# A change to a kernel

A Trainium2 kernel in raw Bass. Each change is traced through the code before it is run; then its result is given, and at the end why.

## The inputs

From the reference program:

~~~python
D_MODEL = 1024
BATCH = 1
SEQ = 1024
DEPTH = 2
SSM_WIDTH = D_MODEL // 2
SSM_GROUP = 16
SSM_GROUPS = SSM_WIDTH // SSM_GROUP
SSM_STATE = 64
DT_MIN = 1e-3
DT_MAX = 1e-1
N_HEADS = 8
QK_NOPE = 64
QK_ROPE = 32
QK_DIM = QK_NOPE + QK_ROPE
V_DIM = 64
Q_LORA = 256
KV_LORA = 128
ROPE_BASE = 10000.0
Q_BLOCK = 128
D_FF = -(-8 * D_MODEL // (3 * 256)) * 256
N_MOD = 6
EPS = 1e-6
IN_SIZES = (SSM_WIDTH, Q_LORA, KV_LORA, QK_ROPE, D_MODEL, D_MODEL)
IN_COLS = SSM_WIDTH + Q_LORA + KV_LORA + QK_ROPE + 2 * D_MODEL
kernel_name = "hybrid_s5_mla_adaln_trunk"
~~~

The reference program's inputs, by name, type and shape:

~~~text
x: float32 [1, 1024, 1024]
c: float32 [1, 1024]
positions: int32 [1, 1024]
w_ada: float32 [2, 1024, 6144]
b_ada: float32 [2, 6144]
norm1_g: float32 [2, 1024]
w_in: float32 [2, 1024, 2976]
ssm_a_re: float32 [2, 32, 64]
ssm_a_im: float32 [2, 32, 64]
ssm_log_dt: float32 [2, 32]
ssm_b_re: float32 [2, 32, 64, 16]
ssm_b_im: float32 [2, 32, 64, 16]
ssm_c_re: float32 [2, 32, 16, 64]
ssm_c_im: float32 [2, 32, 16, 64]
ssm_d: float32 [2, 512]
w_glu: float32 [2, 512, 512]
b_glu: float32 [2, 512]
w_a_out: float32 [2, 512, 1024]
q_norm_g: float32 [2, 256]
w_uq: float32 [2, 256, 768]
kv_norm_g: float32 [2, 128]
w_uk: float32 [2, 128, 512]
w_uv: float32 [2, 128, 512]
w_b_out: float32 [2, 512, 1024]
w_out: float32 [2, 1024, 1024]
norm2_g: float32 [2, 1024]
w_gate: float32 [2, 1024, 2816]
w_up: float32 [2, 1024, 2816]
w_down: float32 [2, 2816, 1024]
final_g: float32 [1024]
~~~

## The kernel

This version passes the check below. Parts that the changes do not touch are left out, as marked.

~~~python
from contextlib import ExitStack
import math
import numpy as np
import concourse.bass as bass
from concourse import mybir
from concourse.alu_op_type import AluOpType as ALU
ACT = mybir.ActivationFunctionType
F32 = mybir.dt.float32
F32R = mybir.dt.float32r
BF16 = mybir.dt.bfloat16
I32 = mybir.dt.int32
P = 128
EPS = 1e-6
QK_NOPE, QK_ROPE, V_DIM = 64, 32, 64
QK_DIM = QK_NOPE + QK_ROPE
MASKED = 1e30
TWO_PI_PARTS = (6.28125, 0.0019350051879882812, 3.0199159819567e-07)
ROUND = 12582912.0
MAX_ANGLE = 3.1415925
ROPE_ROWS = 6
CONSTS = 19
DVE_CONSTS = 7
# ... lines 23 to 26 left out
    def __init__(self, sem, per_layer, before=0):
        self.sem, self.per_layer, self.before = sem, per_layer, before
    def at(self, l, n):
        return l * self.per_layer + (n + self.before)
# ... lines 31 to 43 left out
def trunk(nc, x, c, positions, w_ada, b_ada, norm1_g, w_in, ssm_a_re, ssm_a_im, ssm_log_dt, ssm_b_re,
          ssm_b_im, ssm_c_re, ssm_c_im, ssm_d, w_glu, b_glu, w_a_out, q_norm_g, w_uq, kv_norm_g, w_uk,
          w_uv, w_b_out, w_out, norm2_g, w_gate, w_up, w_down, final_g, rope_const, out):
    DEPTH, D, _ = w_ada.shape
    SEQ = x.shape[1]
    KT = D // P
    TT = SEQ // P
    HALF = SEQ // 2
    SSM = w_glu.shape[1]
    G, N_STATE, M = ssm_b_re.shape[1:]
    CH = 8
    NC = SEQ // CH
    Q_LORA, KV_LORA = w_uq.shape[1], w_uk.shape[1]
    HEADS = w_uk.shape[2] // QK_NOPE
    PAIRS = HEADS // 2
    FT = w_gate.shape[2] // P
    CHUNKS = FT // 2
    SPLIT = (0, SSM, SSM + Q_LORA, SSM + Q_LORA + KV_LORA, SSM + Q_LORA + KV_LORA + QK_ROPE)
    assert (D, SEQ, SSM, G, N_STATE, M, Q_LORA, KV_LORA, HEADS) == (1024, 1024, 512, 32, 64, 16, 256, 128, 8)
    assert CH * M == P and FT % 2 == 0 and CHUNKS % 2 == 1
    U_U = 0
    U_GATE = 4
    U_CQ, U_CKV, U_KR = 20, 22, 23
    U_HEAD = 24
    U_GLU = 32
    U_MERGE = 34
    U_OUT = 42
    U_FFN = 50
    UNITS = U_FFN + 3 * FT
    assert UNITS % 2 == 0
    xs_dram = nc.dram_tensor("xs_scratch", (P, KT, SEQ), F32, kind="Internal").ap()
    gate_dram = nc.dram_tensor("gate_scratch", (2 * KT, P, SEQ), F32, kind="Internal").ap()
    u_dram = nc.dram_tensor("u_scratch", (P, G, CH, M), F32, kind="Internal").ap()
    ctx = ExitStack()
    with ctx:
# ... lines 79 to 81 left out
        def sb(name, shape, dt=F32):
            size = itemsize[dt] * int(np.prod(shape[1:]))
            t = nc.alloc_sbuf_tensor_at(name, list(shape), dt, offset=where[0])
            where[0] += (size + 31) // 32 * 32
            assert where[0] <= nc.sbuf_usable_end, (name, where[0])
            return t
# ... lines 88 to 118 left out
        K = 1024
        def place(kib):
            where[0] = zero + kib * K
# ... lines 122 to 146 left out
        t_ring = sb("t_ring", [P, 2, SEQ])
        rb = sb("rb", [P, SEQ])
        place(0)
        v_hi = sb("v_hi", [P, TT, P], F32R)
        v_lo = sb("v_lo", [P, TT, P], F32R)
        q_f = sb("q_f", [P, SEQ])
        place(32)
        q_hi = sb("q_hi", [P, 2, SEQ], F32R)
        q_lo = sb("q_lo", [P, 2, SEQ], F32R)
        probs = sb("probs", [P, 3, SEQ])
        pt_hi = sb("pt_hi", [P, 2, TT, 2 * P], F32R)
        pt_lo = sb("pt_lo", [P, 2, TT, 2 * P], F32R)
        assert where[0] <= zero + 96 * K
        place(96)
        o_hi = sb("o_hi", [P, PAIRS, SEQ], F32R)
        o_lo = sb("o_lo", [P, PAIRS, SEQ], F32R)
        place(0)
        yc = sb("yc", [P, CH, SSM])
        be = sb("be", [P, 2, 4, CH, M])
        m_v2 = sb("m_v2", [P, 2, 4, CH, M])
        m_1 = sb("m_1", [P, 2, 4, CH, M])
        m_2 = sb("m_2", [P, 2, 4, CH, M])
        m_tmp = sb("m_tmp", [P, 2, 4, CH, M])
        mt_1 = sb("mt_1", [P, 2, 4, P])
        mt_2 = sb("mt_2", [P, 2, 4, P])
# ... lines 172 to 235 left out
        ps = ctx.enter_context(nc.psum_tensor("ps", [P, 8, 512], F32))
        def pair(b, lo=0, hi=P):
            return ps[lo:hi, b:b + 2, :].rearrange("p a b -> p (a b)")
        credits = []
        def count(name, per_layer, before=0, credit=0):
            counter = Count(ctx.enter_context(nc.semaphore(name)), per_layer, before + credit)
            if credit:
                credits.append((counter, credit))
            return counter
        SLOT = 32 * (UNITS // 2)
# ... lines 246 to 299 left out
        k_hi_done = count("k_hi_done", 2 * PAIRS)
        k_ready = count("k_ready", 2 * PAIRS)
        q_mm = count("q_mm", 2 * PAIRS)
        q_rot = count("q_rot", 2 * PAIRS)
        q_hi_done = count("q_hi_done", 2 * PAIRS)
        q_ready = count("q_ready", 2 * PAIRS)
        s_mm = count("s_mm", 16 * PAIRS)
        s_max = count("s_max", 16 * PAIRS)
        p_exp = count("p_exp", 16 * PAIRS, credit=1)
        p_inv = count("p_inv", 16 * PAIRS)
        p_ready = count("p_ready", 16 * PAIRS)
        pt_mm = count("pt_mm", 32 * PAIRS)
        pt_hi_done = count("pt_hi_done", 32 * PAIRS)
        pt_ready = count("pt_ready", 32 * PAIRS, credit=1)
        pv_mm = count("pv_mm", 8 * PAIRS, credit=1)
        o_hi_done = count("o_hi_done", 4 * PAIRS)
        o_ready = count("o_ready", 4 * PAIRS, credit=1)
        s5_loaded = count("s5_loaded", 16 * 14)
        s5_pe = count("s5_pe", 9, credit=1)
        s5_dve = count("s5_dve", S5_DVE_STEPS)
        s5_act = count("s5_act", 3)
        mat_step = count("mat_step", 9 * 8, credit=1)
        ub_loaded = [count("ub0_loaded", 16 * 4), count("ub1_loaded", 16 * 4)]
        s5_tr = count("s5_tr", 3 * 8)
        s5_tr_ev = count("s5_tr_ev", 3 * 8, credit=1)
        toe_col_mm = count("toe_col_mm", 8)
        toe_col_done = count("toe_col_done", 8)
        toe_mm = count("toe_mm", 8, credit=2)
        toe_ready = count("toe_ready", 8, credit=1)
        v12_mm = count("v12_mm", 8)
        rot_step = count("rot_step", 18 * 8, credit=1)
        y_gelu = count("y_gelu", 8, credit=1)
        yt_mm = count("yt_mm", 8)
        yt_ev = count("yt_ev", 8)
# ... lines 334 to 357 left out
        def wait(eng, counter, l, n):
            eng.wait_ge(counter.sem, counter.at(l, n))
        def apart(eng):
            eng.sem_inc(waited.sem, 1)
        abar_powers = powers[:, :, 0, :, :]
        def raw_slot(n):
            return raw[:, n % 2, :]
        def unit_ready(eng, l, n, q=0):
            eng.wait_ge(w_lo_done.sem, w_lo_done.at(l, n + 1) + 2 * q)
        def plain(view):
            return [(lambda t: t, view)]
        def head_pieces(parity_cols):
            def dst(a, b):
                return lambda t: t[:, 0:2 * P].rearrange("p (k n) -> p k n", k=2)[:, :, a:b]
            def src(a, b):
                return lambda t: t[:, 0:2 * QK_DIM].rearrange("p (k n) -> p k n", k=2)[:, :, a:b]
            return [(dst(0, 96), src(0, 96)), (dst(96, 112), src(80, 96)), (dst(112, 128), src(64, 80)),
                    (lambda t: t[:, 256:384], lambda t: t[:, 192:320])]
        PLAIN = [(lambda t: t, lambda t: t)]
        HEAD = head_pieces(None)
        def kr_pieces():
            def src(a, b):
                return lambda t: t[:, 0:KT * QK_ROPE].rearrange("p (k n) -> p k n", k=KT)[:, :, a:b]
            def dst(a, b):
                return lambda t: t.rearrange("p (k n) -> p k n", k=KT)[:, :, a:b]
            return [(dst(0, 32), src(0, 32)), (dst(32, 64), src(0, 32)),
                    (dst(64, 80), src(16, 32)), (dst(80, 96), src(0, 16)),
                    (dst(96, 112), src(16, 32)), (dst(112, 128), src(0, 16))]
        KR = kr_pieces()
        def split_hi(act, l, n, q=0, pieces=PLAIN):
            s = n % 2
            act.wait_ge(raw_loaded[s].sem, raw_loaded[s].at(l, 32 * (n // 2 + 1)) + 32 * q)
            act.wait_ge(unit_used.sem, unit_used.at(l, max(n - 1, 0)) + 2 * q)
            for dst, src in pieces:
                last = act.activation(dst(whi[:, s, :]), src(raw[:, s, :]), ACT.Copy)
            last.then_inc(w_hi_done.sem, 1)
        def split_lo(pool, l, n, q=0, pieces=PLAIN):
            s = n % 2
            pool.wait_ge(w_hi_done.sem, w_hi_done.at(l, n + 1) + 2 * q)
            for dst, src in pieces:
                last = pool.tensor_tensor(dst(wlo[:, s, :]), src(raw[:, s, :]), dst(whi[:, s, :].bitcast(F32)),
                                          ALU.subtract)
            last.then_inc(w_lo_done.sem, 1)
        def load_unit(sp, l, n, parts, q=0):
            s = n % 2
            sp.wait_ge(w_lo_done.sem, w_lo_done.at(l, max(n - 1, 0)) + 2 * q)
            assert len(parts) == 2
            for dst, src in parts:
                sp.dma_start(dst, src).then_inc(raw_loaded[s].sem, 16)
        def products(pe, outs, w_h, w_l, xs, first, last):
            for o, (x_h, _) in zip(outs, xs):
                pe.matmul(o, w_h, x_h, start=first, stop=False)
            for o, (_, x_l) in zip(outs, xs):
                pe.matmul(o, w_h, x_l, start=False, stop=False)
            return [pe.matmul(o, w_l, x_h, start=False, stop=last) for o, (x_h, _) in zip(outs, xs)]
        def halves(hi, lo, k):
            return [(hi[:, k, t * HALF:(t + 1) * HALF], lo[:, k, t * HALF:(t + 1) * HALF]) for t in range(2)]
        def tile_products(pe, s, bank, hi, lo, kts, n_cols=P, col=0, first=True, last=True):
            kts = list(kts)
            view_h = whi[:, s, :].rearrange("p (k n) -> p k n", n=n_cols)
            view_l = wlo[:, s, :].rearrange("p (k n) -> p k n", n=n_cols)
            for wk, xk in kts:
                end = products(pe, [ps[:, bank, :], ps[:, bank + 1, :]], view_h[:, wk, col:col + P],
                               view_l[:, wk, col:col + P], halves(hi, lo, xk),
                               first and wk == kts[0][0], last and wk == kts[-1][0])
            return end
        block = ctx.enter_context(nc.Block())
        @block.sync
        def _(sp):
# ... lines 427 to 437 left out
            sp.dma_start(pos_i[:, :], positions[0].rearrange("(o n) -> o n", o=1).broadcast_to([P, SEQ]))\
                .then_inc(const_loaded.sem, 16)
            sp.dma_start(posq_i[:, :], positions[0].rearrange("(t p) -> p t", p=P), allow_slow_non_contiguous=True).then_inc(const_loaded.sem, 16)
            def load_ada(l, m, k, at_l, number):
                s = k % 2
                if number is not None:
                    sp.wait_ge(ada_used.sem, number)
                    apart(sp)
                sp.dma_start(ada_raw[:, s, :], w_ada[l][k * P:(k + 1) * P, m]).then_inc(ada_loaded[s].sem, 16)
# ... lines 447 to 454 left out
                def u_unit(n):
                    src = w_in_l[2 * n * P:(2 * n + 2) * P, 0:SSM]
                    return [(raw[:, n % 2, k * SSM:(k + 1) * SSM], src[k * P:(k + 1) * P, :]) for k in range(2)]
                def tile_unit(n, w, col, kts=KT):
                    src = w[:, col].rearrange("(k p) n -> p k n", p=P)
                    dst = raw[:, n % 2, 0:kts * P].rearrange("p (k n) -> p k n", k=kts)
                    h = kts // 2
                    return [(dst[:, 0:h, :], src[:, 0:h, :]), (dst[:, h:kts, :], src[:, h:kts, :])]
# ... lines 463 to 541 left out
                def ffn_unit(n, w, col):
                    return tile_unit(n, w[l], col)
                def down_unit(n, rows, d):
                    src = w_down[l][rows, d * 4 * P:(d + 1) * 4 * P].rearrange("(k p) n -> k p n", p=P)
                    return [(raw[:, n % 2, k * 4 * P:(k + 1) * 4 * P], src[k]) for k in range(2)]
# ... lines 547 to 570 left out
        def _(pool):
# ... lines 572 to 575 left out
            def add_squares(l, occ, k):
                n = (KT - 1) * occ + k
                wait(pool, sq_ready, l, KT * occ + k + 1)
                if k > 1:
                    wait(pool, sq_added, l, n - 1)
                pool.tensor_tensor(sq_sum[:, :], t_ring[:, 0, :] if k == 1 else sq_sum[:, :], t_ring[:, k % 2, :],
                                   ALU.add).then_inc(sq_added.sem, 1)
            for k in range(1, KT):
                add_squares(0, 0, k)
            with pool.Fori(0, DEPTH) as l:
                for n in range(U_GATE):
                    split_lo(pool, l, n)
                apart(pool)
                with pool.Fori(0, 4) as i:
                    for j in range(4):
                        split_lo(pool, l, U_GATE + j, 2 * i)
                for n in (U_CQ, U_CQ + 1, U_CKV):
                    split_lo(pool, l, n)
                split_lo(pool, l, U_KR, 0, KR)
                apart(pool)
                with pool.Fori(0, PAIRS) as i:
                    for j in range(2):
                        split_lo(pool, l, U_HEAD + j, i, HEAD)
                split_lo(pool, l, U_GLU)
                split_lo(pool, l, U_GLU + 1)
                wait(pool, s5_dve, l, S5_DVE_STEPS)
                apart(pool)
                with pool.Fori(0, 4) as i:
                    for j in range(2):
                        pool.wait_ge(toe_mm.sem, toe_mm.at(l, j - 1) + 2 * i)
                        grp = bass.ds((i * 2 + j) * 4, 4)
                        step = [9 * j]
                        def by_powers(v, powers):
                            return v[:, grp, powers].unsqueeze(3).broadcast_to([P, 4, CH, M])
                        def by_channels(v):
                            return v[:, grp, :].unsqueeze(2).broadcast_to([P, 4, CH, M])
                        def combine(dst, p_a, v_a, p_b, v_b, powers, op):
                            pool.wait_ge(mat_step.sem, mat_step.at(l, step[0]) + 18 * i)
                            pool.tensor_tensor(m_tmp[:, 0], by_powers(p_a, powers), by_channels(v_a), ALU.mult)\
                                .then_inc(mat_step.sem, 1)
                            pool.tensor_tensor(m_tmp[:, 1], by_powers(p_b, powers), by_channels(v_b), ALU.mult)\
                                .then_inc(mat_step.sem, 1)
                            pool.wait_ge(mat_step.sem, mat_step.at(l, step[0] + 2) + 18 * i)
                            pool.tensor_tensor(dst, m_tmp[:, 0], m_tmp[:, 1], op).then_inc(mat_step.sem, 1)
                            step[0] += 3
# ... lines 621 to 647 left out
        def _(pe):
# ... lines 649 to 662 left out
            def mod_products():
                for n in range(KT):
                    last = pe.matmul(ps[:, 7, n:n + 1], ada_acc[:, n * P:(n + 1) * P], ones_col[:, :],
                                     start=True, stop=True)
                last.then_inc(mod_mm.sem, 1)
            def mean_squares(l, occ):
                wait(pe, sq_added, l, (KT - 1) * (occ + 1))
                for t in range(TT):
                    last = pe.matmul(ps[:, 6, t:t + 1], sq_sum[:, t * P:(t + 1) * P], mean_col[:, :],
                                     start=True, stop=True)
                last.then_inc(sq_mm.sem, 1)
            def norm_scale(l, occ):
                wait(pe, rstd_ready, l, occ + 1)
                for t in range(TT):
                    last = pe.matmul(ps[:, 4 + t // 4, (t % 4) * P:(t % 4 + 1) * P],
                                     rstd[:, 0, t:t + 1].broadcast_to([P, P]), ident[:, 0:P], start=True, stop=True)
                last.then_inc(rb_mm.sem, 1)
# ... lines 680 to 683 left out
            with pe.Fori(0, DEPTH) as l:
# ... lines 685 to 739 left out
                def queries(s, bank):
                    w_h, w_l = whi[:, s, :], wlo[:, s, :]
                    for k in range(2):
                        end = products(pe, [ps[:, bank, :], ps[:, bank + 1, :]], w_h[:, k * P:(k + 1) * P],
                                       w_l[:, k * P:(k + 1) * P], halves(latn_hi, latn_lo, k), k == 0, k == 1)
                    end[1].then_inc(q_mm.sem, 1)
                def even_queries(i, ahead):
                    unit_ready(pe, l, U_HEAD + 2 * ahead, i)
                    if ahead:
                        pe.wait_ge(p_exp.sem, p_exp.at(l, 15) + 16 * i)
                    queries(even, 0)
                def both_keys(i, ahead):
                    if ahead:
                        pe.wait_ge(p_exp.sem, p_exp.at(l, 16) + 16 * i)
                    for t in range(2):
                        last = products(pe, [ps[:, 2 + t, :]], whi[:, even, 256:384], wlo[:, even, 256:384],
                                        [halves(latn_hi, latn_lo, 2)[t]], True, True)[0]
                    last.then_inc(k_mm.sem, 1)
                def attention_pair(i, last_pair):
                    def scores(g):
                        head = g // 8
                        q = slice((g % 8) * P, (g % 8 + 1) * P)
                        b = 2 * (g % 2)
                        if g >= 2:
                            pe.wait_ge(p_exp.sem, p_exp.at(l, g - 1) + 16 * i)
                        for t in range(2):
                            kk = slice(t * HALF, (t + 1) * HALF)
                            first = pe.matmul(ps[:, b + t, :], q_hi[:, head, q], k_hi[:, head, kk], start=True, stop=False)
                            if t == 0 and g in (0, 3):
                                first.then_inc(unit_used.sem, 1)
                            pe.matmul(ps[:, b + t, :], q_hi[:, head, q], k_lo[:, head, kk], start=False, stop=False)
                            last = pe.matmul(ps[:, b + t, :], q_lo[:, head, q], k_hi[:, head, kk], start=False, stop=True)
                        last.then_inc(s_mm.sem, 1)
                    def transposes(g):
                        pe.wait_ge(p_ready.sem, p_ready.at(l, g + 1) + 16 * i)
                        for t in range(2):
                            if g:
                                pe.wait_ge(pt_ready.sem, pt_ready.at(l, 2 * g - 1 + t) + 32 * i)
                            for k in range(4):
                                kt = 4 * t + k
                                last = pe.transpose(ps[:, 4 + t, k * P:(k + 1) * P], probs[:, g % 3, kt * P:(kt + 1) * P],
                                                    ident[:, 0:P])
                            last.then_inc(pt_mm.sem, 1)
                    def outputs(n, part):
                        m = n // 2
                        if part == 0:
                            if n % 2 == 0 and m >= 2:
                                pe.wait_ge(o_ready.sem, o_ready.at(l, m - 1) + 4 * i)
                            pe.wait_ge(pt_ready.sem, pt_ready.at(l, 4 * (n + 1)) + 32 * i)
                        out_ = ps[:, 6 + m % 2, (n % 2) * 2 * P:(n % 2 + 1) * 2 * P]
                        for k in range(4 * part, 4 * part + 4):
                            last = products(pe, [out_], v_hi[:, k, :], v_lo[:, k, :],
                                            [(pt_hi[:, n % 2, k, :], pt_lo[:, n % 2, k, :])],
                                            k == 0, k == TT - 1)[0]
                        if part:
                            last.then_inc(pv_mm.sem, 1)
                    def values():
                        unit_ready(pe, l, U_HEAD + 1, i)
                        pe.wait_ge(pt_ready.sem, pt_ready.at(l, 0) + 32 * i)
                        for t in range(TT):
                            tok = slice(t * P, (t + 1) * P)
                            bank = ps[:, 4 + t // 4, (t % 4) * P:(t % 4 + 1) * P]
                            pe.matmul(bank, latn_hi[:, 2, tok], whi[:, odd, 256:384], start=True, stop=False)
                            pe.matmul(bank, latn_hi[:, 2, tok], wlo[:, odd, 256:384], start=False, stop=False)
                            last = pe.matmul(bank, latn_lo[:, 2, tok], whi[:, odd, 256:384], start=False, stop=True)
                            if t % 4 == 3:
                                last.then_inc(v_mm.sem, 1)
                    for g in range(20):
                        if 2 <= g <= 17:
                            if g == 2:
                                pe.wait_ge(v_ready.sem, v_ready.at(l, 2) + 2 * i)
# ... lines 811 to 956 left out
                def down_products(buf, n, q, c_static, c_reg, last_chunk):
                    pe.wait_ge(hid_ready.sem, hid_ready.at(l, 2 * c_static + 2) + c_reg * 2)
                    for d in range(2):
                        unit_ready(pe, l, n + d, q)
                        for nn in range(4):
                            t = 4 * d + nn
                            b = 2 * (t % 2)
                            if t < 2:
                                pe.wait_ge(up_done.sem, up_done.at(l, 2 * c_static + (2 if last_chunk else 3)) + c_reg * 2)
                                pe.wait_ge(dn_ev.sem, dn_ev.at(l, 8 * (c_static - 1) + 7 + t) + c_reg * 8)
                            else:
# ... lines 968 to 970 left out
                            for k in range(2):
                                col = k * 4 * P + nn * P
                                end = products(pe, [ps[:, b, :], ps[:, b + 1, :]], whi[:, s, col:col + P],
                                               wlo[:, s, col:col + P], halves(xs_h, xs_l, k), k == 0, k == 1)
                            end[1].then_inc((dn_mm if nn < 3 else unit_used).sem, 1)
                wait(pe, rb_ready, l, 2)
                wait(pe, mod_ready, l, 6)
# ... lines 978 to 1007 left out
        def _(act):
            def copy(dst, src):
                return act.activation(dst, src, ACT.Copy)
            act.wait_ge(dve_const.sem, DVE_CONSTS + 1)
            act.activation(c_act[:, :], cols[:, 0, ROW_C:ROW_C + KT], ACT.Silu).then_inc(act_const.sem, 1)
            for k in range(0, KT, 2):
                act.wait_ge(xt_mm.sem, k + 1)
                copy(x_sb[:, k, :], pair(2)).then_inc(xt_act.sem, 1)
            act.wait_ge(angles_ready.sem, 1)
            act.activation(sin_t[:, :], ang[:, :], ACT.Sin).then_inc(act_const.sem, 1)
            act.activation(ang_k[:, :], half[:, :], ACT.Sin).then_inc(act_const.sem, 1)
            def squares(l, ahead, k):
                if k < 2:
                    wait(act, h_ready, l, 2 * KT * ahead)
                else:
                    wait(act, sq_added, l, 2 * (KT - 1) * ahead + max(k - 2, 1))
                wait(act, dn_ev, l, KT * CHUNKS * ahead + k + 1 - KT)
                act.activation(t_ring[:, k % 2, :], x_sb[:, k, :], ACT.Square).then_inc(sq_ready.sem, 1)
            def norm(l, occ, shift):
                wait(act, sq_mm, l, occ + 1)
                act.activation(std[:, 0, :], ps[:, 6, 0:TT], ACT.Sqrt, bias=eps_col[:, :]).then_inc(std_ready.sem, 1)
                wait(act, rb_mm, l, occ + 1)
                copy(rb[:, :], pair(4)).then_inc(rb_ready.sem, 1)
                if shift is not None:
                    for k in range(KT):
                        wait(act, t_ready, l, KT * occ + k + 1)
                        act.activation(h_hi[:, k, :], t_ring[:, k % 2, :], ACT.Identity,
                                       bias=mod[:, shift, k:k + 1]).then_inc(h_hi_done.sem, 1)
# ... lines 1036 to 1039 left out
            with act.Fori(0, DEPTH) as l:
# ... lines 1041 to 1047 left out
                for j in range(4):
                    wait(act, u_mm, l, j + 1)
                    copy(uc[:, :, j, :], ps[:, j, :].rearrange("p (g m) -> p g m", m=M)).then_inc(z_act.sem, 1)
                split_hi(act, l, 5)
                wait(act, z_act, l, 4)
# ... lines 1053 to 1076 left out
                for side in range(2):
                    wait(act, lat_rb_mm, l, side + 1)
                    copy(lat_rb[:, side, :], pair(2 * side)).then_inc(lat_rb_ready.sem, 1)
                for a in range(3):
                    wait(act, lat_t, l, a + 1)
                    copy(latn_hi[:, a, :], lat[:, a, :]).then_inc(lat_hi_done.sem, 1)
                wait(act, kr_done, l, 3)
                for head in range(2):
                    copy(k_hi[64:P, head, :], kr_t[64:P, 0, :]).then_inc(kr_hi_done.sem, 1)
                def even_queries_and_keys(i, ahead):
                    act.wait_ge(q_rot.sem, q_rot.at(l, 2 * ahead + 1) + 2 * i)
                    copy(q_hi[:, 0, :], q_f[:, :]).then_inc(q_hi_done.sem, 1)
                    act.wait_ge(k_mm.sem, k_mm.at(l, ahead + 1) + i)
                    for head in range(2):
                        copy(k_hi[0:64, head, :], pair(2, 64 * head, 64 * head + 64)).then_inc(k_hi_done.sem, 1)
                def attention_pair(i, last_pair):
                    def head_output(m):
                        rows = slice(64 * (m // 2), 64 * (m // 2) + 64)
                        cols_ = slice((m % 2) * HALF, (m % 2 + 1) * HALF)
                        act.wait_ge(pv_mm.sem, pv_mm.at(l, 2 * (m + 1)) + 8 * i)
                        copy(o_hi[rows, bass.ds(i, 1), cols_].rearrange("p o n -> p (o n)"), ps[rows, 6 + m % 2, :])\
                            .then_inc(o_hi_done.sem, 1)
                    for g in range(18):
                        if g >= 2:
                            tile = g - 2
                            if tile >= 4 and tile % 2 == 0:
                                act.wait_ge(pv_mm.sem, pv_mm.at(l, tile // 2 - 1) + 8 * i)
                            for t in range(2):
                                act.wait_ge(pt_mm.sem, pt_mm.at(l, 2 * tile + t + 1) + 32 * i)
                                copy(pt_hi[:, tile // 2 % 2, 4 * t:4 * t + 4, (tile % 2) * P:(tile % 2 + 1) * P],
                                     ps[:, 4 + t, :].rearrange("p (k n) -> p k n", k=4)).then_inc(pt_hi_done.sem, 1)
                        if 1 <= g <= 16:
                            r = g - 1
                            act.wait_ge(p_inv.sem, p_inv.at(l, r + 1) + 16 * i)
                            act.activation(probs[:, r % 3, :], probs[:, r % 3, :], ACT.Copy,
                                           scale=row_inv[:, r % 2:r % 2 + 1]).then_inc(p_ready.sem, 1)
                        if g < 16:
                            act.wait_ge(s_max.sem, s_max.at(l, g + 1) + 16 * i)
                            if g >= 3:
                                act.wait_ge(pt_mm.sem, pt_mm.at(l, 2 * (g - 2)) + 32 * i)
                            act.activation(probs[:, g % 3, :], pair(2 * (g % 2)), ACT.Exp, bias=neg_max[:, g % 2:g % 2 + 1],
                                           scale=-1.0, accum_out=row_sum[:, g % 2:g % 2 + 1]).then_inc(p_exp.sem, 1)
                        if g == 0:
                            for t in range(2):
                                act.wait_ge(v_mm.sem, v_mm.at(l, t + 1) + 2 * i)
                                copy(v_hi[:, 4 * t:4 * t + 4, :], ps[:, 4 + t, :].rearrange("p (k n) -> p k n", k=4))\
                                    .then_inc(v_hi_done.sem, 1)
                        if g == 2:
                            act.wait_ge(q_rot.sem, q_rot.at(l, 2) + 2 * i)
                            copy(q_hi[:, 1, :], q_f[:, :]).then_inc(q_hi_done.sem, 1)
                        if g in (1, 4):
                            if last_pair:
                                split_hi(act, l, U_GLU + g // 4)
                            else:
                                split_hi(act, l, U_HEAD + 2 + g // 4, i, HEAD)
                        if g >= 8 and g % 4 == 0:
                            head_output((g - 8) // 4)
                    if not last_pair:
                        even_queries_and_keys(i, 1)
                    head_output(3)
# ... lines 1137 to 1148 left out
                def batch_inputs(b, i):
                    for s, (dst, bank) in enumerate(((mt_1, 0), (mt_2, 1), (ut, 3))):
                        act.wait_ge(s5_tr.sem, s5_tr.at(l, 3 * b + s + 1) + 6 * i)
                        copy(dst[:, b % 2, :, :], ps[:, bank, :].rearrange("p (g n) -> p g n", g=4))\
                            .then_inc(s5_tr_ev.sem, 1)
                    act.wait_ge(toe_col_mm.sem, toe_col_mm.at(l, b + 1) + 2 * i)
                    copy(toe_col[:, :, :], ps[:, 2, 0:4 * M].rearrange("p (g m) -> p g m", g=4))\
                        .then_inc(toe_col_done.sem, 1)
                def batch_outputs(b, i):
                    act.wait_ge(s5_pe.sem, s5_pe.at(l, b + 2) + 2 * i)
                    act.activation(yc[:, :, bass.ds((2 * i + b) * 4 * M, 4 * M)].rearrange("p j (g m) -> p j g m", m=M),
                                   ps[:, 6 + b % 2, :].rearrange("p (g j m) -> p j g m", g=4, m=M),
                                   ACT.Gelu_apprx_tanh).then_inc(y_gelu.sem, 1)
# ... lines 1162 to 1175 left out
                for q in range(4):
                    wait(act, yt_ev, l, 2 * q + 2)
                    copy(y_hi[:, q, :], yt[:, q, :]).then_inc(y_hi_done.sem, 1)
                def glu_hi(n):
                    wait(act, glu_mul, l, n + 1)
                    copy(yg_hi[:, n, :], glu_s[:, n % 2, :]).then_inc(yg_hi_done.sem, 1)
                for n in range(4):
                    if n % 2:
                        if n == 1:
                            split_hi(act, l, U_MERGE)
                        wait(act, unit_used, l, U_GLU + n // 2 + 1)
                    else:
                        wait(act, glu_mm, l, n // 2 + 1)
# ... lines 1189 to 1213 left out
                def up_part(n, q, c_static, c_reg, buf):
                    for a in range(2):
                        split_hi(act, l, n + 2 * a + 2, q)
                        act.wait_ge(unit_used.sem, unit_used.at(l, n + 2 * a + 1) + 2 * q)
                        act.wait_ge(hid_ready.sem, hid_ready.at(l, max(2 * (c_static - 1) + a + 1, 0)) + 2 * c_reg)
                        act.activation(silu[:, a, :], pair(4 * a), ACT.Silu).then_inc(silu_done.sem, 1)
                        split_hi(act, l, n + 2 * a + 3, q)
                        act.wait_ge(up_done.sem, up_done.at(l, 2 * c_static + a + 1) + 2 * c_reg)
                        copy(hid_hi[:, buf, a, :], silu[:, a, :]).then_inc(hid_hi_done.sem, 1)
                up_part(U_FFN, 0, 0, 0, 0)
                apart(act)
# ... lines 1225 to 1233 left out
            for t in range(TT):
                act.wait_ge(fin_mm.sem, t + 1)
                if t >= 2:
                    act.wait_ge(out_done[t % 2].sem, 16 * (t // 2))
                copy(o_row[:, t % 2, :], pair(2 * (t % 2))).then_inc(fin_ev.sem, 1)
        @block.vector
        def _(dve):
            def lo_of(out, value, hi):
                return dve.tensor_tensor(out, value, hi.bitcast(F32), ALU.subtract)
            dve.memset(ones_col[:, :], 1.0).then_inc(dve_const.sem, 1)
# ... lines 1244 to 1253 left out
            def ada_product(l, n, k, at_q=0):
                s = k % 2
                dve.wait_ge(ada_loaded[s].sem, ada_loaded[s].at(l, 16 * (n // 2 + 1)) + 8 * at_q)
                dve.wait_ge(ada_used.sem, ada_used.at(l, n) + at_q)
                if k == 0:
                    last = dve.tensor_scalar(ada_acc[:, :], ada_raw[:, s, :], c_act[:, 0:1], None, ALU.mult)
                else:
                    last = dve.scalar_tensor_tensor(ada_acc[:, :], ada_raw[:, s, :], c_act[:, k:k + 1], ada_acc[:, :],
                                                    ALU.mult, ALU.add)
                last.then_inc(ada_used.sem, 1)
            def modulation(l, n, at_q, dst, bias):
                dve.wait_ge(mod_mm.sem, mod_mm.at(l, n + 1) + at_q)
                apart(dve)
                dve.tensor_tensor(dst, ps[:, 7, 0:KT], bias, ALU.add).then_inc(mod_ready.sem, 1)
# ... lines 1268 to 1272 left out
            def link(inst):
                inst.then_inc(dve_const.sem, 1)
                steps[0] += 1
                dve.wait_ge(dve_const.sem, steps[0])
            def reduce_angle(counted, src, tmp, dst):
                counted(dve.tensor_scalar(tmp, src, 1.0 / (2 * math.pi), ROUND, ALU.mult, ALU.add))
                counted(dve.tensor_scalar(tmp, tmp, ROUND, None, ALU.subtract))
                for part in TWO_PI_PARTS:
                    counted(dve.scalar_tensor_tensor(dst, tmp, -part, src, ALU.mult, ALU.add))
                    src = dst
                counted(dve.tensor_scalar(dst, dst, MAX_ANGLE, -MAX_ANGLE, ALU.min, ALU.max))
# ... lines 1284 to 1320 left out
            def norm(l, occ, gain):
# ... lines 1322 to 1324 left out
                def scaled(k):
                    if k >= 2:
                        wait(dve, h_ready, l, KT * occ + k - 1)
                    dve.scalar_tensor_tensor(t_ring[:, k % 2, :], x_sb[:, k, :], gain[:, k:k + 1], rb[:, :],
                                             ALU.mult, ALU.mult).then_inc(t_ready.sem, 1)
                scaled(0)
                for k in range(KT):
# ... lines 1332 to 1334 left out
                    dve.scalar_tensor_tensor(h_lo[:, k, :], t_ring[:, k % 2, :], mod[:, 3 * occ, k:k + 1],
                                             h_hi[:, k, :].bitcast(F32), ALU.add, ALU.subtract).then_inc(h_ready.sem, 1)
            with dve.Fori(0, DEPTH) as l:
                dve.tensor_copy(pcol[:, :], cols[:, bass.ds(l, 1), :].rearrange("p o r -> p (o r)")).then_inc(pcol_ready.sem, 1)
# ... lines 1339 to 1365 left out
                for a in range(3):
                    wait(dve, lat_hi_done, l, a + 1)
                    lo_of(latn_lo[:, a, :], lat[:, a, :], latn_hi[:, a, :]).then_inc(lat_ready.sem, 1)
                wait(dve, unit_used, l, U_KR + 1)
                dve.tensor_tensor(kr_t[64:P, 0, :], pair(6, 0, 64), tk[0:64, :], ALU.mult).then_inc(kr_done.sem, 1)
# ... lines 1371 to 1373 left out
                for head in range(2):
                    wait(dve, kr_hi_done, l, head + 1)
                    lo_of(k_lo[64:P, head, :], kr_t[64:P, 0, :], k_hi[64:P, head, :]).then_inc(kr_ready.sem, 1)
                def queries(i, head, ahead=0):
                    dve.wait_ge(q_mm.sem, q_mm.at(l, 2 * ahead + head + 1) + 2 * i)
                    dve.tensor_tensor(q_f[:, :], pair(6 * head), tq[:, :], ALU.mult).then_inc(q_rot.sem, 1)
                def queries_lo(i, head, ahead=0):
                    dve.wait_ge(q_hi_done.sem, q_hi_done.at(l, 2 * ahead + head + 1) + 2 * i)
                    lo_of(q_lo[:, head, :], q_f[:, :], q_hi[:, head, :]).then_inc(q_ready.sem, 1)
                def keys_lo(i, ahead=0):
                    for head in range(2):
                        dve.wait_ge(k_hi_done.sem, k_hi_done.at(l, 2 * ahead + head + 1) + 2 * i)
                        lo_of(k_lo[0:64, head, :], pair(2, 64 * head, 64 * head + 64), k_hi[0:64, head, :])\
                            .then_inc(k_ready.sem, 1)
                def attention_pair(i, last_pair):
                    def head_output(m):
                        rows = slice(64 * (m // 2), 64 * (m // 2) + 64)
                        cols_ = slice((m % 2) * HALF, (m % 2 + 1) * HALF)
                        dve.wait_ge(o_hi_done.sem, o_hi_done.at(l, m + 1) + 4 * i)
                        lo_of(o_lo[rows, bass.ds(i, 1), cols_].rearrange("p o n -> p (o n)"), ps[rows, 6 + m % 2, :],
                              o_hi[rows, bass.ds(i, 1), cols_].rearrange("p o n -> p (o n)")).then_inc(o_ready.sem, 1)
                    for g in range(18):
                        if 1 <= g <= 16:
                            r = g - 1
                            dve.wait_ge(p_exp.sem, p_exp.at(l, r + 1) + 16 * i)
                            if r >= 2:
                                dve.wait_ge(p_ready.sem, p_ready.at(l, r - 1) + 16 * i)
                            dve.reciprocal(row_inv[:, r % 2:r % 2 + 1], row_sum[:, r % 2:r % 2 + 1]).then_inc(p_inv.sem, 1)
                        if g >= 2:
                            tile = g - 2
                            for t in range(2):
                                dve.wait_ge(pt_hi_done.sem, pt_hi_done.at(l, 2 * tile + t + 1) + 32 * i)
                                at = (slice(None), tile // 2 % 2, slice(4 * t, 4 * t + 4), slice((tile % 2) * P, (tile % 2 + 1) * P))
                                lo_of(pt_lo[at], ps[:, 4 + t, :].rearrange("p (k n) -> p k n", k=4), pt_hi[at])\
                                    .then_inc(pt_ready.sem, 1)
                        if g < 16:
                            dve.wait_ge(s_mm.sem, s_mm.at(l, g + 1) + 16 * i)
                            apart(dve)
                            s = pair(2 * (g % 2))
                            dve.tensor_tensor_reduce(out=s, in0=s, in1=mask[:, g % TT, :], scale=1.0, scalar=3e38,
                                                     op0=ALU.add, op1=ALU.min, accum_out=neg_max[:, g % 2:g % 2 + 1])\
                                .then_inc(s_max.sem, 1)
                        if g == 0:
                            for t in range(2):
                                dve.wait_ge(v_hi_done.sem, v_hi_done.at(l, t + 1) + 2 * i)
                                lo_of(v_lo[:, 4 * t:4 * t + 4, :], ps[:, 4 + t, :].rearrange("p (k n) -> p k n", k=4),
                                      v_hi[:, 4 * t:4 * t + 4, :]).then_inc(v_ready.sem, 1)
                        if g == 2:
                            queries(i, 1)
                            queries_lo(i, 1)
                        if g == 17 and not last_pair:
                            queries(i, 0, 1)
                        if g >= 8 and g % 4 == 0:
                            head_output((g - 8) // 4)
                    if not last_pair:
                        queries_lo(i, 0, 1)
                        keys_lo(i, 1)
                    head_output(3)
# ... lines 1432 to 1438 left out
                n_s5 = [0]
                def s5(inst, linked=True):
                    inst.then_inc(s5_dve.sem, 1)
                    n_s5[0] += 1
                    if linked:
                        wait(dve, s5_dve, l, n_s5[0])
# ... lines 1445 to 1519 left out
                with dve.Fori(0, 4) as i:
                    for j in range(2):
                        first_group = (2 * i + j) * 4
                        grp = bass.ds(first_group, 4)
                        at_rot = [18 * j]
                        def rot(inst, linked=True):
                            inst.then_inc(rot_step.sem, 1)
                            at_rot[0] += 1
                            if linked:
                                dve.wait_ge(rot_step.sem, rot_step.at(l, at_rot[0]) + 36 * i)
                        def fine(side):
                            return powers[:, side, 1, grp, :].unsqueeze(2).broadcast_to([P, 4, 8, 16])
                        def coarse(side):
                            return powers[:, side, 2, grp, 0:8].unsqueeze(3).broadcast_to([P, 4, 8, 16])
                        def by_chunk(view):
                            return view.rearrange("p g (a b) -> p g a b", b=16)
# ... lines 1536 to 1540 left out
                        def by_powers(table):
                            return table[:, grp, 1:CH + 1].unsqueeze(3).broadcast_to([P, 4, CH, M])
                        def by_step(view):
                            return view.rearrange("p g (j m) -> p g j m", m=M)
# ... lines 1545 to 1569 left out
                for q in range(4):
                    wait(dve, y_hi_done, l, q + 1)
                    lo_of(y_lo[:, q, :], yt[:, q, :], y_hi[:, q, :]).then_inc(y_ready.sem, 1)
                for n in range(4):
                    wait(dve, glu_sig, l, n + 1)
                    dve.tensor_tensor(glu_s[:, n % 2, :], yt[:, n, :], glu_s[:, n % 2, :], ALU.mult).then_inc(glu_mul.sem, 1)
                    wait(dve, yg_hi_done, l, n + 1)
                    lo_of(yg_lo[:, n, :], glu_s[:, n % 2, :], yg_hi[:, n, :]).then_inc(yg_ready.sem, 1)
                apart(dve)
                with dve.Fori(0, 4) as i:
                    for j in range(2):
# ... lines 1581 to 1589 left out
                        lo_of(mg_lo[:, tile, :].rearrange("p o n -> p (o n)"), m_sum[:, :],
                              mg_hi[:, tile, :].rearrange("p o n -> p (o n)")).then_inc(mg_ready.sem, 1)
                wait(dve, x_back, l, 16)
                apart(dve)
# ... lines 1594 to 1611 left out
                def up_part(n, q, c_static, c_reg, buf):
                    for a in range(2):
                        dve.wait_ge(unit_used.sem, unit_used.at(l, n + 2 * a + 2) + 2 * q)
                        dve.wait_ge(silu_done.sem, silu_done.at(l, 2 * c_static + a + 1) + 2 * c_reg)
                        dve.tensor_tensor(silu[:, a, :], silu[:, a, :], pair(4 * a + 2), ALU.mult).then_inc(up_done.sem, 1)
                        dve.wait_ge(hid_hi_done.sem, hid_hi_done.at(l, 2 * c_static + a + 1) + 2 * c_reg)
                        lo_of(hid_lo[:, buf, a, :], silu[:, a, :], hid_hi[:, buf, a, :]).then_inc(hid_ready.sem, 1)
                def down_part(n, q, c_static, c_reg):
                    for t in range(KT):
                        if t % 4 < 3:
                            dve.wait_ge(dn_mm.sem, dn_mm.at(l, 6 * c_static + 3 * (t // 4) + t % 4 + 1) + 6 * c_reg)
                        else:
                            dve.wait_ge(unit_used.sem, unit_used.at(l, n + t // 4 + 1) + 2 * q)
                        dve.wait_ge(dn_ev.sem, dn_ev.at(l, 8 * (c_static - 1) + t + 1) + 8 * c_reg)
                        dve.scalar_tensor_tensor(x_sb[:, t, :], pair(2 * (t % 2)), mod[:, 5, t:t + 1], x_sb[:, t, :],
                                                 ALU.mult, ALU.add).then_inc(dn_ev.sem, 1)
# ... lines 1628 to 1641 left out
INPUTS = ("x", "c", "positions", "w_ada", "b_ada", "norm1_g", "w_in", "ssm_a_re", "ssm_a_im", "ssm_log_dt",
# ... lines 1643 to 1645 left out
def kernel(**inputs):
    import concourse.bacc as bacc
    from concourse.bass_utils import run_bass_kernel_spmd
    nc = bacc.Bacc("TRN2", target_bir_lowering=False, num_devices=1)
    arrays = {f"in_{name}": np.ascontiguousarray(inputs[name]) for name in INPUTS}
    arrays["in_rope_const"] = rope_rows()
    args = [nc.dram_tensor(name, a.shape, mybir.dt.from_np(a.dtype), kind="ExternalInput").ap()
            for name, a in arrays.items()]
    out = nc.dram_tensor("out", arrays["in_x"].shape, F32, kind="ExternalOutput").ap()
    trunk(nc, *args, out)
    return run_bass_kernel_spmd(nc, [arrays], core_ids=[0]).results[0]["out"]
~~~

## The check

Each version is built for the chip and then run in the instruction-level simulator with its race detector on. The run must end, and the outputs must be finite and agree with the reference within bounds. A version can fail by a data race, a semaphore race, a deadlock, NaN or inf, wrong values, a read of memory that it has not written, or a refusal by the build. The simulator fills memory that was never written with NaN and refuses most reads of bytes that still belong to an earlier tile.

## Change 1, to the kernel above

~~~diff
--- before.py
+++ after.py
@@ -156,6 +156,7 @@
         probs = sb("probs", [P, 3, SEQ])
         pt_hi = sb("pt_hi", [P, 2, TT, 2 * P], F32R)
         pt_lo = sb("pt_lo", [P, 2, TT, 2 * P], F32R)
+        pt_f = sb("pt_f", [P, 2, HALF])
         assert where[0] <= zero + 96 * K
         place(96)
         o_hi = sb("o_hi", [P, PAIRS, SEQ], F32R)
@@ -309,8 +310,10 @@
         p_inv = count("p_inv", 16 * PAIRS)
         p_ready = count("p_ready", 16 * PAIRS)
         pt_mm = count("pt_mm", 32 * PAIRS)
+        pt_split = count("pt_split", 16 * PAIRS)
         pt_hi_done = count("pt_hi_done", 32 * PAIRS)
-        pt_ready = count("pt_ready", 32 * PAIRS, credit=1)
+        pt_ready = [count("pt0_ready", 16 * PAIRS, credit=1),
+                    count("pt1_ready", 16 * PAIRS, credit=1)]
         pv_mm = count("pv_mm", 8 * PAIRS, credit=1)
         o_hi_done = count("o_hi_done", 4 * PAIRS)
         o_ready = count("o_ready", 4 * PAIRS, credit=1)
@@ -592,12 +595,27 @@
                 for n in (U_CQ, U_CQ + 1, U_CKV):
                     split_lo(pool, l, n)
                 split_lo(pool, l, U_KR, 0, KR)
+                for j in range(2):
+                    split_lo(pool, l, U_HEAD + j, 0, HEAD)
+                def attention_pair(i, last_pair):
+                    for tile in range(16):
+                        if tile in (0, 3):
+                            if last_pair:
+                                split_lo(pool, l, U_GLU + tile // 3)
+                            else:
+                                split_lo(pool, l, U_HEAD + 2 + tile // 3, i, HEAD)
+                        pool.wait_ge(pt_hi_done.sem, pt_hi_done.at(l, 2 * tile + 2) + 32 * i)
+                        apart(pool)
+                        at = (slice(None), tile // 2 % 2, slice(4, 8), slice((tile % 2) * P, (tile % 2 + 1) * P))
+                        whole = pt_f[:, tile % 2, :].rearrange("p (k n) -> p k n", k=4)
+                        pool.tensor_copy(pt_hi[at], whole).then_inc(pt_split.sem, 1)
+                        pool.wait_ge(pt_split.sem, pt_split.at(l, tile + 1) + 16 * i)
+                        pool.tensor_tensor(pt_lo[at], whole, pt_hi[at].bitcast(F32), ALU.subtract)\
+                            .then_inc(pt_ready[1].sem, 1)
                 apart(pool)
-                with pool.Fori(0, PAIRS) as i:
-                    for j in range(2):
-                        split_lo(pool, l, U_HEAD + j, i, HEAD)
-                split_lo(pool, l, U_GLU)
-                split_lo(pool, l, U_GLU + 1)
+                with pool.Fori(0, PAIRS - 1) as i:
+                    attention_pair(i, False)
+                attention_pair(PAIRS - 1, True)
                 wait(pool, s5_dve, l, S5_DVE_STEPS)
                 apart(pool)
                 with pool.Fori(0, 4) as i:
@@ -774,7 +792,10 @@
                         pe.wait_ge(p_ready.sem, p_ready.at(l, g + 1) + 16 * i)
                         for t in range(2):
                             if g:
-                                pe.wait_ge(pt_ready.sem, pt_ready.at(l, 2 * g - 1 + t) + 32 * i)
+                                if t == 0:
+                                    pe.wait_ge(pt_ready[0].sem, pt_ready[0].at(l, g) + 16 * i)
+                                else:
+                                    pe.wait_ge(pt_hi_done.sem, pt_hi_done.at(l, 2 * g) + 32 * i)
                             for k in range(4):
                                 kt = 4 * t + k
                                 last = pe.transpose(ps[:, 4 + t, k * P:(k + 1) * P], probs[:, g % 3, kt * P:(kt + 1) * P],
@@ -785,7 +806,8 @@
                         if part == 0:
                             if n % 2 == 0 and m >= 2:
                                 pe.wait_ge(o_ready.sem, o_ready.at(l, m - 1) + 4 * i)
-                            pe.wait_ge(pt_ready.sem, pt_ready.at(l, 4 * (n + 1)) + 32 * i)
+                            for ready in pt_ready:
+                                pe.wait_ge(ready.sem, ready.at(l, 2 * (n + 1)) + 16 * i)
                         out_ = ps[:, 6 + m % 2, (n % 2) * 2 * P:(n % 2 + 1) * 2 * P]
                         for k in range(4 * part, 4 * part + 4):
                             last = products(pe, [out_], v_hi[:, k, :], v_lo[:, k, :],
@@ -795,7 +817,8 @@
                             last.then_inc(pv_mm.sem, 1)
                     def values():
                         unit_ready(pe, l, U_HEAD + 1, i)
-                        pe.wait_ge(pt_ready.sem, pt_ready.at(l, 0) + 32 * i)
+                        for ready in pt_ready:
+                            pe.wait_ge(ready.sem, ready.at(l, 0) + 16 * i)
                         for t in range(TT):
                             tok = slice(t * P, (t + 1) * P)
                             bank = ps[:, 4 + t // 4, (t % 4) * P:(t % 4 + 1) * P]
@@ -1101,10 +1124,13 @@
                             tile = g - 2
                             if tile >= 4 and tile % 2 == 0:
                                 act.wait_ge(pv_mm.sem, pv_mm.at(l, tile // 2 - 1) + 8 * i)
-                            for t in range(2):
-                                act.wait_ge(pt_mm.sem, pt_mm.at(l, 2 * tile + t + 1) + 32 * i)
-                                copy(pt_hi[:, tile // 2 % 2, 4 * t:4 * t + 4, (tile % 2) * P:(tile % 2 + 1) * P],
-                                     ps[:, 4 + t, :].rearrange("p (k n) -> p k n", k=4)).then_inc(pt_hi_done.sem, 1)
+                            act.wait_ge(pt_mm.sem, pt_mm.at(l, 2 * tile + 1) + 32 * i)
+                            copy(pt_hi[:, tile // 2 % 2, 0:4, (tile % 2) * P:(tile % 2 + 1) * P],
+                                 ps[:, 4, :].rearrange("p (k n) -> p k n", k=4)).then_inc(pt_hi_done.sem, 1)
+                            act.wait_ge(pt_mm.sem, pt_mm.at(l, 2 * tile + 2) + 32 * i)
+                            if tile >= 2:
+                                act.wait_ge(pt_ready[1].sem, pt_ready[1].at(l, tile - 1) + 16 * i)
+                            copy(pt_f[:, tile % 2, :], ps[:, 5, :]).then_inc(pt_hi_done.sem, 1)
                         if 1 <= g <= 16:
                             r = g - 1
                             act.wait_ge(p_inv.sem, p_inv.at(l, r + 1) + 16 * i)
@@ -1401,11 +1427,10 @@
                             dve.reciprocal(row_inv[:, r % 2:r % 2 + 1], row_sum[:, r % 2:r % 2 + 1]).then_inc(p_inv.sem, 1)
                         if g >= 2:
                             tile = g - 2
-                            for t in range(2):
-                                dve.wait_ge(pt_hi_done.sem, pt_hi_done.at(l, 2 * tile + t + 1) + 32 * i)
-                                at = (slice(None), tile // 2 % 2, slice(4 * t, 4 * t + 4), slice((tile % 2) * P, (tile % 2 + 1) * P))
-                                lo_of(pt_lo[at], ps[:, 4 + t, :].rearrange("p (k n) -> p k n", k=4), pt_hi[at])\
-                                    .then_inc(pt_ready.sem, 1)
+                            dve.wait_ge(pt_hi_done.sem, pt_hi_done.at(l, 2 * tile + 1) + 32 * i)
+                            at = (slice(None), tile // 2 % 2, slice(0, 4), slice((tile % 2) * P, (tile % 2 + 1) * P))
+                            lo_of(pt_lo[at], ps[:, 4, :].rearrange("p (k n) -> p k n", k=4), pt_hi[at])\
+                                .then_inc(pt_ready[0].sem, 1)
                         if g < 16:
                             dve.wait_ge(s_mm.sem, s_mm.at(l, g + 1) + 16 * i)
                             apart(dve)
~~~

### Trace

1. Hunks in order.
- SBUF: `pt_f`, [P, 2, 512] F32, is added after `pt_lo`.
- Semaphores: `pt_split` (16 per pair) is new. `pt_ready` becomes a list of two, each 16 per pair with credit 1.
- Pool: units U_HEAD and U_HEAD+1 are split before the loop. `attention_pair` interleaves later unit splits with 16 tiles that write `pt_hi[.., 4:8, ..]` and `pt_lo[.., 4:8, ..]`. The last pair is peeled off.
- PE `transposes`: bank 4 waits on `pt_ready[0]`, bank 5 on `pt_hi_done`.
- PE `outputs` and `values`: both wait on both counters.
- ACT: bank 4 goes to `pt_hi[.., 0:4, ..]`, bank 5 to `pt_f`.
- DVE: only the bank 4 residual remains.

2. Space. From `place(32)`: `q_hi` 8192, `q_lo` 8192, `probs` 12288, `pt_hi` 2·8·256·4 = 16384, `pt_lo` 16384, a total of 61440 bytes = 60 KiB. `pt_f` adds 2·512·4 = 4096. The end is 32 + 60 + 4 = 96 KiB, so `assert where[0] <= zero + 96 * K` holds with equality, and `o_hi` starts exactly there.

3. Does another phase's buffer overlap bytes 92–96 KiB while `pt_f` is live? Other overlays are left out, so none is named here. The printed ordering is this: the first ACT write follows `pt_mm`, deep in the attention chain, and Pool's last read precedes its tile 15 increment, which PE needs in `outputs(7, 0)`. A DMA into that gap during attention cannot be excluded from the printed lines; none is printed.

4. Operands. Pool reads `pt_f` and `pt_hi` and writes `pt_hi` and `pt_lo`, all in SBUF. The Trainium skill's PSUM page forbids GpSimd any PSUM operand, and there is none; ACT carries bank 5 out first. `whole` is [P, 4, 128]. `pt_hi[at]` drops the integer index and is also [P, 4, 128]. The F32R high part is made by a copy with F32R output, and the residual uses `pt_hi[at].bitcast(F32)`, so high plus low restores `whole` whatever the rounding does.

5. Does Pool's subtract read the high part too early? The copy increments `pt_split`. The subtract waits for `pt_split.at(l, tile + 1) + 16 * i`: tile 0 of pair 0 waits 1, tile 7 waits 8, tile 15 waits 16, and pair 1 tile 0 waits 17. Nothing else increments it, and its per-layer count is 64 = 16·4. Closed.

6. Is `pt_f` overwritten before Pool has read it? ACT for tile 2 waits `pt_ready[1].at(l, 1)`, that is 1 credit + 1, so tile 0 is finished. Tile 3 waits for tile 1, and tile 15 (slot 1) waits for 14 finishes, tiles 0–13, which covers tile 13. Tiles 0 and 1 of the next pair have no such wait.
PE's `values()` waits `ready.at(l, 0) + 16 * i` on both counters, so for pair 1 every pair 0 tile is finished. PE then issues v matmuls, later waits `v_ready` at g = 2, and ACT waits on `v_mm` at its g = 0, before tile 0's copy. Pool's reads of slots 0 and 1 therefore precede the rewrite through PE. The same counters carry over to layer 1, at 64 + 1.

7. Is `pt_f` written before Pool reads it? Pool waits `pt_hi_done.at(l, 2 * tile + 2) + 32 * i`. ACT makes two increments per tile, the first for bank 4 and the second for `pt_f`. Tile 0 waits 2, tile 15 waits 32. All come from ACT in order, so 2·tile+2 means the `pt_f` copy has completed. DVE's wait for 2·tile+1 matches the bank 4 copy.

8. Bank reuse. Transposes(g) write bank 4 after `pt_ready[0].at(l, g)`, so DVE has finished tiles 0..g−1, and DVE had waited for ACT's copy. The transposes in bank 5 are now read by ACT alone, and PE waits `pt_hi_done.at(l, 2 * g)`, the second increment of tile g−1. For g = 1 that is 2, for g = 15 it is 30. DVE's removed bank 5 read took its wait with it, and no reader is left uncovered. At the next pair, `values()` waits on both counters; Pool's tile 15 finish implies ACT's bank 5 read finished.

9. Do Pool's writes into `pt_hi` and `pt_lo` hit rows PE still reads? Slot tile//2 % 2 repeats after four tiles. ACT at tile 4 waits `pv_mm.at(l, 1)`, so the output for n = 0 is finished; at tile 14, `pv_mm.at(l, 6)` covers n = 5, the earlier user of slot 1. Those waits precede ACT's increments for that tile, and Pool acts only after them. Odd tiles follow the even one. Across pairs, ACT's `head_output(3)` waits for all eight `pv_mm` of the pair before the next pair starts. Pool writes 4:8 and ACT and DVE write 0:4, so the bytes are disjoint.

10. Does `outputs` see all its operands? n = 0 waits for 2 on each counter, tiles 0 and 1; n = 7 waits for 16 on each. Both waits sit in part 0, ahead of k = 0..7.

11. Unit splits on Pool. Before: units U_HEAD..U_HEAD+7, then U_GLU, U_GLU+1. Now: two up front; in pairs 0–2 two each, `U_HEAD + 2 + tile // 3` with q = i (tile 0 gives +2, tile 3 gives +3); in pair 3, U_GLU and U_GLU+1. That totals 2 + 6 + 2 = 10, in the same order, so `w_lo_done` counts are unchanged.

12. Can Pool's in-order queue close a cycle? At tile 0 it needs ACT's split at g = 1, which needs the unit's DMA and `unit_used` from scores(0). ACT's g = 1 needs no Pool tile. At tile 3 Pool needs ACT's split at the end of g = 4, whose unit freeing comes from scores(3). ACT's g = 4 handles tile 2 and needs only Pool's tile 0; tile 0 needs only g = 1 and g = 2. ACT's g = 5 needs Pool's tile 1, which has no split.
The load of U_HEAD+3 waits for Pool's split of U_HEAD+1, finished before the loop; U_HEAD+4 waits for U_HEAD+2, split at tile 0. In the last pair, the same pattern holds with U_GLU. PE's `outputs(1)` needs Pool tile 3, hence scores(3). The part of the PE loop that places these calls is left out; a normal placement puts scores(3) earlier, since tile 3 must be transposed first. No cycle appears.

13. Semaphore races: each of `pt_split`, `pt_ready[1]` (Pool), `pt_ready[0]` (DVE) and `pt_hi_done` (ACT) has one incrementing engine besides the credit, which `count` appends to `credits`. A hidden use of `pt_ready.sem` cannot be checked; all printed uses are converted.

14. Weighing. No fault was found. The riskiest new access is ACT's rewrite of `pt_f` for tiles 0 and 1 of a following pair, closed by `for ready in pt_ready` in `values()`; within a pair it is closed by `pt_ready[1].at(l, tile - 1)`. The residual risk is an unprinted overlay of 92–96 KiB. The forecast is that the version passes.

Verdict before the run: it passes the check (chance of passing: 80 in 100).

### Result

The version passed the check.

## Why change 1 passed

A near version was refused by the build:

~~~text
ValueError: I-1394 (InstTensorTensor): ins[0], tensor 'ps', is in PSUM, which the Pool engine (nc.gpsimd) cannot read or write, and the compiler refuses it. Issue this instruction on nc.vector or nc.scalar, or give it a tensor in SBUF
  line 1668, in kernel: trunk(nc, *args, out)
  line 571, in trunk: @block.gpsimd
  line 611, in _: attention_pair(i, False)
  line 607, in attention_pair: pool.tensor_tensor(pt_lo[at], ps[:, 5, :].rearrange("p (k n) -> p k n", k=4),
~~~

From that version to this one (the hunks that bear on the fault; 2 others are left out):

~~~diff
--- before.py
+++ after.py
@@ -157,4 +157,5 @@
         pt_hi = sb("pt_hi", [P, 2, TT, 2 * P], F32R)
         pt_lo = sb("pt_lo", [P, 2, TT, 2 * P], F32R)
+        pt_f = sb("pt_f", [P, 2, HALF])
         assert where[0] <= zero + 96 * K
         place(96)
@@ -604,7 +606,11 @@
                                 split_lo(pool, l, U_HEAD + 2 + tile // 3, i, HEAD)
                         pool.wait_ge(pt_hi_done.sem, pt_hi_done.at(l, 2 * tile + 2) + 32 * i)
+                        apart(pool)
                         at = (slice(None), tile // 2 % 2, slice(4, 8), slice((tile % 2) * P, (tile % 2 + 1) * P))
-                        pool.tensor_tensor(pt_lo[at], ps[:, 5, :].rearrange("p (k n) -> p k n", k=4),
-                                           pt_hi[at].bitcast(F32), ALU.subtract).then_inc(pt_ready[1].sem, 1)
+                        whole = pt_f[:, tile % 2, :].rearrange("p (k n) -> p k n", k=4)
+                        pool.tensor_copy(pt_hi[at], whole).then_inc(pt_split.sem, 1)
+                        pool.wait_ge(pt_split.sem, pt_split.at(l, tile + 1) + 16 * i)
+                        pool.tensor_tensor(pt_lo[at], whole, pt_hi[at].bitcast(F32), ALU.subtract)\
+                            .then_inc(pt_ready[1].sem, 1)
                 apart(pool)
                 with pool.Fori(0, PAIRS - 1) as i:
@@ -1116,8 +1125,11 @@
                             if tile >= 4 and tile % 2 == 0:
                                 act.wait_ge(pv_mm.sem, pv_mm.at(l, tile // 2 - 1) + 8 * i)
-                            for t in range(2):
-                                act.wait_ge(pt_mm.sem, pt_mm.at(l, 2 * tile + t + 1) + 32 * i)
-                                copy(pt_hi[:, tile // 2 % 2, 4 * t:4 * t + 4, (tile % 2) * P:(tile % 2 + 1) * P],
-                                     ps[:, 4 + t, :].rearrange("p (k n) -> p k n", k=4)).then_inc(pt_hi_done.sem, 1)
+                            act.wait_ge(pt_mm.sem, pt_mm.at(l, 2 * tile + 1) + 32 * i)
+                            copy(pt_hi[:, tile // 2 % 2, 0:4, (tile % 2) * P:(tile % 2 + 1) * P],
+                                 ps[:, 4, :].rearrange("p (k n) -> p k n", k=4)).then_inc(pt_hi_done.sem, 1)
+                            act.wait_ge(pt_mm.sem, pt_mm.at(l, 2 * tile + 2) + 32 * i)
+                            if tile >= 2:
+                                act.wait_ge(pt_ready[1].sem, pt_ready[1].at(l, tile - 1) + 16 * i)
+                            copy(pt_f[:, tile % 2, :], ps[:, 5, :]).then_inc(pt_hi_done.sem, 1)
                         if 1 <= g <= 16:
                             r = g - 1
~~~

The easiest place to break is Pool taking over the upper half of the probability transposes, because those values are born in PSUM bank 5. The passing version never shows that bank to Pool: ACT runs `copy(pt_f[:, tile % 2, :], ps[:, 5, :])`, and Pool's `whole = pt_f[:, tile % 2, :]...` feeds both `tensor_copy` and the subtract from SBUF.

The near version subtracted straight from the bank: `pool.tensor_tensor(pt_lo[at], ps[:, 5, :]...`. The build refused it: ins[0], tensor 'ps', is in PSUM, which Pool cannot read or write. The rule that decides is stated by the message and by the Trainium skill's PSUM page, which gives GpSimd no PSUM access at all.

The staging buffer adds its own hazards. `pt_f` has two slots, so ACT waits `pt_ready[1].at(l, tile - 1)` before reusing one. The first two tiles of a later pair are covered by `values()` waiting on both `pt_ready` counters. Removing either wait is not run. The buffer fits: 60 KiB plus 4 KiB from offset 32 ends exactly at 96 KiB.

The trace in hindsight. Step 4 decided it: Pool's operands are all in SBUF because ACT carries bank 5 out first. Steps 6 and 7 close the slot reuse and the first read. Recounted: tile 15 waits for 14 Pool finishes, tiles 0 to 13; bank 5 at g = 15 waits 30; ten unit splits remain in the same order. Steps 3 and 12 rested partly on left-out lines, the other overlays and the PE call order; the pass settles both in the simulator, as it does the credits assumed in step 13. A chip is not run.

To carry over. When work on matmul or transpose results moves to GpSimd, check that every operand was first copied from PSUM to SBUF by ScalarE or VectorE. Then check the waits on the staging slots, including the first tiles of the next loop trip.
